# A change to a kernel

A Trainium2 kernel in Tile. Each change is traced through the code before it is run; then its result is given, and at the end why.

## The inputs

From the reference program:

~~~python
D_MODEL = 1024
BATCH = 1
SEQ = 256
DEPTH = 2
GRID_W = 64
CTX_LEN = 256
N_HEADS = 8
N_KV_HEADS = 2
HEAD_DIM = 128
Q_PER_KV = N_HEADS // N_KV_HEADS
ROPE_THETA = 10000.0
Q_BLOCK = 128
GLA_HEADS = 4
GLA_DK = D_MODEL // 2 // GLA_HEADS
GLA_DV = D_MODEL // GLA_HEADS
GLA_RANK = 16
GLA_TAU = 16.0
GLA_CHUNK = 64
CONV_CH = D_MODEL
CONV_WIDTH = 31
D_FF = -(-8 * D_MODEL // (3 * 256)) * 256
ALPHA = (2.0 * DEPTH) ** 0.25
BETA = (8.0 * DEPTH) ** -0.25
NORM_EPS = 1e-6
ATT_Q = N_HEADS * HEAD_DIM
ATT_KV = N_KV_HEADS * HEAD_DIM
GLA_K = GLA_HEADS * GLA_DK
GLA_V = GLA_HEADS * GLA_DV
N_BRANCH = 3
MEM_SPLITS = (ATT_KV, ATT_KV, GLA_K, GLA_V, 2 * GLA_RANK)
REST_SPLITS = (ATT_Q, GLA_K, GLA_V, 2 * CONV_CH, N_BRANCH * D_MODEL)
MEM_COLS = sum(MEM_SPLITS)
IN_COLS = MEM_COLS + sum(REST_SPLITS)
kernel_name = 'hybrid_gla_conformer_gqa_diffusion_trunk'
_drawn_inputs = setup_inputs
def setup_inputs(seed: int = 0) -> dict:
    key = jax.random.key(seed)
    ks = jax.random.split(key, 27)
    def nrm(i, shape, scale):
        return jax.random.normal(ks[i], shape, jnp.float32) * scale
    D = D_MODEL
    L = DEPTH
    return {
        'x': nrm(0, (BATCH, SEQ, D), 1.0),
        'c': nrm(1, (BATCH, D), 1.0),
        'ctx': nrm(2, (BATCH, CTX_LEN, D), 1.0),
        'c_ctx': nrm(3, (D,), 1.0),
        'w_ada': nrm(4, (L, D, 6 * D), 0.3 * D ** -0.5),
        'b_ada': nrm(5, (L, 6 * D), 0.02),
        'w_in': nrm(6, (L, D, IN_COLS), D ** -0.5),
        'q_norm': 1.0 + nrm(7, (L, HEAD_DIM), 0.02),
        'k_norm': 1.0 + nrm(8, (L, HEAD_DIM), 0.02),
        'w_att_o': nrm(9, (L, ATT_Q, D), ATT_Q ** -0.5),
        'gla_w_a2': nrm(10, (L, 2, GLA_RANK, GLA_K), GLA_RANK ** -0.5),
        'gla_b_a': nrm(11, (L, 2, GLA_K), 0.5),
        'gla_norm': 1.0 + nrm(12, (L, GLA_DV), 0.02),
        'w_gla_o': nrm(13, (L, GLA_V, D), GLA_V ** -0.5),
        'conv_w_dw': nrm(14, (L, CONV_WIDTH, 1, CONV_CH), CONV_WIDTH ** -0.5),
        'conv_b_dw': nrm(15, (L, CONV_CH), 0.02),
        'conv_ln_g': 1.0 + nrm(16, (L, CONV_CH), 0.02),
        'conv_ln_b': nrm(17, (L, CONV_CH), 0.02),
        'w_conv_o': nrm(18, (L, CONV_CH, D), CONV_CH ** -0.5),
        'w_out': nrm(19, (L, D, D), BETA * D ** -0.5),
        'ln1_g': 1.0 + nrm(20, (L, D), 0.02),
        'ln1_b': nrm(21, (L, D), 0.02),
        'w_ff_gate': nrm(22, (L, D, D_FF), D ** -0.5),
        'w_ff_up': nrm(23, (L, D, D_FF), D ** -0.5),
        'w_ff_down': nrm(24, (L, D_FF, D), BETA * D_FF ** -0.5),
        'ln2_g': 1.0 + nrm(25, (L, D), 0.02),
        'ln2_b': nrm(26, (L, D), 0.02),
    }
def setup_inputs(seed=0):
    import zlib
    import numpy as np
    out = dict(_drawn_inputs(seed))
    spreads = {}
    factors = {'ctx': 8.0,
     'c_ctx': 8.0,
     'b_ada': 6.691,
     'q_norm': 8.0,
     'k_norm': 8.0,
     'w_att_o': 7.242,
     'gla_w_a2': 8.0,
     'gla_b_a': 8.0,
     'gla_norm': 28.108,
     'conv_b_dw': 8.0,
     'conv_ln_g': 29.324,
     'conv_ln_b': 28.357}
    for name, (base, spread) in spreads.items():
        noise = np.random.default_rng([zlib.crc32(name.encode()), seed]).standard_normal(out[name].shape)
        drawn = base * np.exp(spread * noise) if base else spread * noise
        out[name] = jnp.asarray(drawn.astype(out[name].dtype))
    for name, factor in factors.items():
        out[name] = (out[name] * factor).astype(out[name].dtype)
    return out
~~~

## The kernel

This version passes the check below. Parts that the changes do not touch are left out, as marked.

~~~python
import math
import numpy as np
import concourse.bacc as bacc
import concourse.bass as bass
import concourse.tile as tile
from concourse import mybir
from concourse.bass_utils import run_bass_kernel_spmd
from concourse.masks import make_identity
F32 = mybir.dt.float32
F32R = mybir.dt.float32r
U8 = mybir.dt.uint8
BF16 = mybir.dt.bfloat16
AF = mybir.ActivationFunctionType
ALU = mybir.AluOpType
AX = mybir.AxisListType
DEPTH = 2
D = 1024
KC = 8
NH = 8
HD = 128
GH = 4
CW = 31
DFF = 2816
FC = DFF // 128
ALPHA = (2.0 * DEPTH) ** 0.25
EPS = 1e-6
QSCALE = 128 ** -0.5
CONV_LAG = (2500, 2500)
EVAC = 400
LATE = 80
NX_GLU, NX_FF = 2, 3
LEVELS = (1, 2, 4, 8, 16, 32, 64)
OFF = {1: 0, 2: 256, 4: 384, 8: 448, 16: 480, 32: 496, 64: 504, 128: 508}
NSUM = 510
FM_KG, FM_QG, FM_R, FM_GA, FM_GG, FM_GATE = 0, 4, 8, 16, 24, 32
C_TAP, C_CB, C_CG, C_CBETA, C_BA, C_GN, C_QN, C_KN, NCOL = 0, 248, 256, 264, 272, 280, 282, 283, 284
def cap(t, off, dims):
    a = t[:]
    return bass.AP(tensor=a.tensor, offset=a.offset + off, ap=[list(a.ap[0])] + [list(d) for d in dims])
def win(y, sel, off):
    return cap(y, sel.start * 271 + off, [[271, sel.stop - sel.start], [1, 256]])
class Trunk:
    BUFS = dict(hl=32, y=8, qt=8, kv=2, g=6, raw=5, whi=3, wlo=2, t4=4, tA=2, tB=4, pt=2, S=3, h1=3, sm=10, sa=8, sg=6, st=4,
                mc=4, cacc=1, jk=1)
    def __init__(self, nc, tc, I, O, pool, psum, cpool):
        self.nc, self.tc, self.I, self.O = nc, tc, I, O
        self.pool, self.psum, self.cpool = pool, psum, cpool
        self.n = 0
        self.fenced = self.lastmm = None
        self.bg = []
        self.ahead = 30
    def nm(self, s):
        self.n += 1
        return f"{s}_{self.n}"
    def T(self, tag, shape, dt=F32, name=None):
        return self.pool.tile(shape, dt, tag=tag, bufs=self.BUFS[tag], name=self.nm(name or tag))
    def pair(self, tag="hl"):
        return self.T(tag, [128, 512], F32R, name="hi"), self.T(tag, [128, 512], F32R, name="lo")
    def PS(self, tag, shape=(128, 512)):
        return self.psum.tile(list(shape), F32, tag=tag, bufs=dict(mm=4, tr=2, sd=2)[tag], name=self.nm(tag))
    def step(self, n=1):
        for _ in range(n):
            for g in self.bg[:2]:
                try:
                    next(g)
                except StopIteration:
                    self.bg.remove(g)
    def rstd(self, out, in_, mul, add, n, tag="sm"):
        nc = self.nc
        t = self.T(tag, [128, 4])
        if mul is None:
            nc.gpsimd.tensor_scalar(out=t[:, :n], in0=in_, scalar1=add, scalar2=None, op0=ALU.add)
        else:
            nc.gpsimd.tensor_scalar(out=t[:, :n], in0=in_, scalar1=mul, scalar2=add, op0=ALU.mult, op1=ALU.add)
        nc.gpsimd.tensor_tensor(out=out, in0=t[:, :n], in1=self.mhalf.to_broadcast([128, n]), op=ALU.pow)
    def split(self, hi, lo, src, eng=None):
        nc = self.nc
        nc.scalar.activation(out=hi, in_=src, func=AF.Copy)
        (eng or nc.vector).tensor_tensor(out=lo, in0=src, in1=hi.bitcast(F32), op=ALU.subtract)
    def wload(self, src, n=1024):
        nc, tc = self.nc, self.tc
        with tc.high_priority(offset=self.ahead):
            raw = self.T("raw", [128, 1024])
            nc.sync.dma_start(out=raw[:, :n], in_=src)
            hi = self.T("whi", [128, 1024], F32R)
            lo = self.T("wlo", [128, 1024], F32R)
            self.split(hi[:, :n], lo[:, :n], raw[:, :n])
        return hi, lo
    def wload_hl(self, src):
        nc = self.nc
        with self.tc.high_priority(offset=self.ahead):
            raw = self.T("raw", [128, 1024])
            nc.sync.dma_start(out=raw, in_=src)
            his, los = [], []
            for kk in range(2):
                hi, lo = self.pair()
                self.split(hi, lo, raw[:, kk * 512:(kk + 1) * 512])
                his.append(hi)
                los.append(lo)
        return his, los
    def evac(self):
        return self.tc.high_priority(offset=EVAC)
    def after(self, i, name):
        self.tc.add_manual_dep(i.ins, name, mybir.DependencyInfo(
            mybir.DependencyClass.NoSync, mybir.DependencyReason.DATA), reason="order")
    def mm(self, *a, **k):
        i = self.nc.tensor.matmul(*a, **k)
        if self.fenced is not None:
            self.after(i, self.fenced)
            self.fenced = None
        self.lastmm = i.ins.name
    def fence(self):
        self.fenced = self.lastmm
    def mm3(self, ps, w, xs, first, last):
        (wh, wl), (xh, xl) = w, xs
        mm = self.mm
        mm(ps, wh, xh, start=first, stop=False)
        mm(ps, wh, xl, start=False, stop=False)
        mm(ps, wl, xh, start=False, stop=last)
    def fm(self, src, ps, mov, m=128):
        hi, lo = self.wload(src, KC * m)
        for k in range(KC):
            s = slice(k * m, (k + 1) * m)
            self.mm3(ps, (hi[:, s], lo[:, s]), mov[k], k == 0, k == KC - 1)
    def tm(self, srcs, stat, tiles, tail, done, pre=None, ncol=512, deep=False):
        pss = [self.PS("mm") for _ in tiles]
        nk = 2 * len(srcs)
        mm = self.mm
        def part(i, t, j, hi, lo):
            o = pss[i][:, :ncol]
            for kk in range(2):
                k = 2 * j + kk
                s = slice(kk * ncol, (kk + 1) * ncol)
                wh, wl = (hi[kk], lo[kk]) if deep and j >= len(srcs) - tail else (hi[:, s], lo[:, s])
                xh, xl = stat(t, k)
                mm(o, xh, wh, start=(k == 0), stop=False)
                mm(o, xh, wl, start=False, stop=False)
                mm(o, xl, wh, start=False, stop=(k == nk - 1))
# ... lines 139 to 156 left out
    def consts(self):
        nc, I, cp = self.nc, self.I, self.cpool
        def C(name, shape, dt=F32):
            return cp.tile(shape, dt, name=name)
# ... lines 161 to 170 left out
        for g in range(2):
            nc.vector.tensor_reduce(out=self.sel[:, g:g + 1], in_=self.ident[:, 16 * g:128:32], op=ALU.add, axis=AX.X)
        self.sc = C("sc", [128, KC, 32])
        self.masks = C("masks", [128, len(LEVELS), 128], U8)
    def load_consts(self):
        nc, I = self.nc, self.I
        mf = self.T("t4", [128, len(LEVELS), 128], name="mf")
        nc.sync.dma_start(out=mf, in_=I["masks"])
        nc.vector.tensor_copy(self.masks, mf)
    def layer_consts(self, l):
        nc, I = self.nc, self.I
        cols = self.cpool.tile([128, NCOL], F32, tag="cols", bufs=1, name=self.nm("cols"))
        nc.sync.dma_start(out=cols, in_=I["cols"][l])
        for a, n in ((C_TAP, 8 * CW), (C_CG, 16), (C_GN, 2)):
            nc.vector.tensor_scalar(out=cols[:, a:a + n], in0=cols[:, a:a + n], scalar1=0.5, scalar2=None,
                                    op0=ALU.mult)
        self.col = cols
        qk = self.T("h1", [128, 2, 128], name="qk")
        nc.sync.dma_start(out=qk, in_=I["qknorm"][l].unsqueeze(0).to_broadcast([128, 2, 128]))
        cs = self.T("t4", [128, 2, 2, 128], name="cs")
# ... lines 191 to 197 left out
    def silu_c(self):
        nc = self.nc
        c = self.T("tB", [128, KC, 32])
        nc.sync.dma_start(out=c, in_=self.I["cc"])
        t = self.T("tB", [128, KC, 32])
        nc.scalar.activation(out=t, in_=c, func=AF.Tanh, scale=0.5)
        nc.vector.tensor_scalar(out=t, in0=t, scalar1=0.5, scalar2=0.5, op0=ALU.mult, op1=ALU.add)
        nc.vector.tensor_tensor(out=self.sc, in0=t, in1=c, op=ALU.mult)
    def ada_head(self, l, res):
        nc, I = self.nc, self.I
# ... lines 208 to 238 left out
    def ada_gen(self, l, r, res):
        nc, I = self.nc, self.I
        ps = self.PS("mm")
        for k in range(KC):
            for hf in range(2):
# ... lines 244 to 246 left out
                for g in range(2):
                    gg = 2 * hf + g
                    nc.tensor.matmul(ps[32 * gg:32 * gg + 32, :], self.sc[:, k, :], raw[:, g * 512:(g + 1) * 512],
                                     start=(k == 0), stop=(k == KC - 1))
            yield
        b = self.T("tB", [128, 512])
        nc.sync.dma_start(out=b, in_=I["b_ada"][l, r - 1])
        m = self.T("tB", [128, 512])
        nc.vector.tensor_tensor(out=m, in0=ps, in1=b, op=ALU.add)
        tr = self.PS("tr", (128, 4, 128))
        for t in range(4):
            nc.tensor.transpose(tr[:, t, :], m[:, t * 128:(t + 1) * 128], self.ident)
        mc = self.T("mc", [128, 32], name="modcol")
        for s in range(2):
# ... lines 261 to 263 left out
        if r == 2:
            for s in range(2):
                nc.vector.tensor_scalar(out=mc[:, s * 16:s * 16 + 8], in0=mc[:, s * 16:s * 16 + 8],
                                        scalar1=1.0, scalar2=None, op0=ALU.add)
        for s in range(2):
            for n in range(2):
                row = 32 * (n + 2 * (r - 1)) + 16 * s
                nc.sync.dma_start(out=self.grow[2 * l + r - 1][s:s + 1, n * 512:(n + 1) * 512], in_=m[row:row + 1, :])
        res[(l, r)] = mc
        yield
    def stats(self, st):
        nc = self.nc
        mv = self.T("sm", [128, 2])
        nc.vector.bn_aggr(out=mv, in_=st)
        rs = self.T("sm", [128, 1])
        self.rstd(rs, mv[:, 1:2], None, EPS, 1)
        return mv, rs
    def modulate(self, xn, s, shc, scc, h, col, ks=range(0, KC, 2)):
        nc = self.nc
        for k2 in ks:
            tr = self.PS("tr", (128, 2, 256))
            for kk in range(2):
                for t in range(2):
                    nc.tensor.transpose(tr[:, kk, t * 128:(t + 1) * 128],
                                        xn[t][(k2 + kk) // 4][:, (k2 + kk) % 4 * 128:((k2 + kk) % 4 + 1) * 128], self.ident)
            for kk in range(2):
                k = k2 + kk
                hi, lo = h(k)
                a = slice(col(k), col(k) + 256)
                t = self.T("h1", [128, 256], name="mt")
                for out in (hi[:, a], t):
                    nc.scalar.activation(out=out, in_=tr[:, kk, :], func=AF.Identity,
                                         scale=scc[:, k:k + 1], bias=shc[:, k:k + 1])
                nc.vector.tensor_tensor(out=lo[:, a], in0=t, in1=hi[:, a].bitcast(F32), op=ALU.subtract)
    def k_proc(self, t, ps, rope):
        nc = self.nc
        kn = self.T("h1", [128, 2, 128], name="kn")
        with self.evac():
            nc.scalar.activation(out=kn, in_=ps[:, :256].rearrange("p (v d) -> p v d", v=2), func=AF.Copy)
            nc.scalar.activation(out=self.v[:, t, :], in_=ps[:, 256:512], func=AF.Copy)
        ss = self.T("sm", [128, 2])
        for v in range(2):
# ... lines 306 to 309 left out
        if rope:
            kr = self.T("h1", [128, 2, 128], name="kr")
            self.roped(kn, kr, self.rope[1][:, t], 2, nc.gpsimd)
            kn = kr
        nc.vector.tensor_tensor(out=kn, in0=kn, in1=rk.unsqueeze(2).to_broadcast([128, 2, 128]), op=ALU.mult)
        with self.tc.high_priority(offset=-LATE):
            tr = self.PS("tr", (128, 2, 128))
            for v in range(2):
                nc.tensor.transpose(tr[:, v, :], kn[:, v, :], self.ident)
            nc.scalar.activation(out=self.kT[:, :, t * 128:(t + 1) * 128], in_=tr, func=AF.Copy,
                                 scale=1.0 if rope else self.col[:, C_KN:C_KN + 1])
    def roped(self, x, c, tab, n, eng):
        eng.tensor_tensor(out=c, in0=x, in1=tab[:, 0:1, :].to_broadcast([128, n, 128]), op=ALU.mult)
        eng.tensor_tensor(out=x, in0=x, in1=tab[:, 1:2, :].to_broadcast([128, n, 128]), op=ALU.mult)
        sw = x.rearrange("p n (i two) -> p n i two", two=2)
        cw = c.rearrange("p n (i two) -> p n i two", two=2)
        eng.tensor_tensor(out=cw, in0=cw, in1=sw[:, :, :, ::-1], op=ALU.add)
    def q_proc(self, t, n, ps, rope):
        nc = self.nc
        ss = self.T("sm", [128, 4])
        sc = self.cpool.tile([128, 4], F32, tag="qsc", bufs=16, name=self.nm("qsc"))
        pv = ps.rearrange("p (h d) -> p h d", h=4)
        qr = self.T("tB", [128, 4, 128], name="qr")
        with self.evac():
            for h in range(4):
# ... lines 335 to 338 left out
            else:
                nc.scalar.activation(out=qr, in_=pv, func=AF.Copy)
        self.rstd(sc, ss, None, HD * EPS, 4)
        qT = self.T("qt", [128, 4, 128], name="qT")
        with self.tc.high_priority(offset=-LATE):
            tr = self.PS("mm" if n else "tr", (128, 4, 128))
            for h in range(4):
                nc.tensor.transpose(tr[:, h, :], qr[:, h, :], self.ident)
            nc.scalar.activation(out=qT, in_=tr, func=AF.Copy, scale=1.0 if rope else self.col[:, C_QN:C_QN + 1])
        self.qT[(t, n)] = (qT, sc)
    def attend(self, st, n, oa, ntok):
# ... lines 350 to 353 left out
        P = {}
        def scores(hh, tt):
            qT, sc = self.qT[(2 * st + tt, n)]
            ps = self.PS("sd")
            nc.tensor.matmul(ps[:, :nk], qT[:, hh, :], self.kT[:, n, ko:512], start=True, stop=True)
            mx = self.T("sa", [128, 1])
            nc.vector.tensor_reduce(out=mx, in_=ps[:, :nk], op=ALU.max, axis=AX.X)
            nb = self.T("sa", [128, 1])
            nc.vector.scalar_tensor_tensor(out=nb, in0=mx, scalar=-1.0, in1=sc[:, hh:hh + 1],
                                           op0=ALU.mult, op1=ALU.mult)
            p = self.T("tA", [128, 512], name="P")
            sm = self.T("sa", [128, 1])
            nc.scalar.activation(out=p[:, :nk], in_=ps[:, :nk], func=AF.Exp, scale=sc[:, hh:hh + 1], bias=nb,
                                 accum_out=sm)
            ri = self.T("sa", [128, 1])
            nc.vector.reciprocal(out=ri, in_=sm)
            nc.vector.tensor_scalar(out=p[:, :nk], in0=p[:, :nk], scalar1=ri, scalar2=None, op0=ALU.mult)
            P[(hh, tt)] = p
        def values(hh, tt):
            h = 4 * n + hh
            t = 2 * st + tt
            p = P.pop((hh, tt))
            tr = self.PS("tr", (128, 4, 128))
            for c in range(nkc):
                nc.tensor.transpose(tr[:, c, :], p[:, c * 128:(c + 1) * 128], self.ident)
            pt = self.T("pt", [128, 4, 128], name="pt")
            nc.scalar.activation(out=pt[:, :nkc], in_=tr[:, :nkc, :], func=AF.Copy)
            po = self.PS("sd", (128, 128))
            for c in range(nkc):
                nc.tensor.matmul(po, self.v[:, ko // 128 + c, n * 128:(n + 1) * 128],
                                 pt[:, c, :], start=(c == 0), stop=(c == nkc - 1))
            cpg = 512 // ntok
            hi, lo = oa[h // cpg]
            a = (h % cpg) * 256 + t * 128
            self.split(hi[:, a:a + 128], lo[:, a:a + 128], po)
        units = [(hh, tt) for hh in range(4) for tt in range(2)]
        for i, u in enumerate(units + [None]):
            if u:
                scores(*u)
            if i:
                values(*units[i - 1])
            if i % 2 == 0 and i:
                yield
    def gla_prep(self, h):
        nc = self.nc
        ea = [self.T("tB", [128, 512], name="ea") for _ in range(2)]
        sums = [self.T("t4", [128, 2, NSUM], name="sums") for _ in range(2)]
        w2 = self.T("h1", [128, 2, 128], name="w2")
        nc.sync.dma_start(out=w2[:32], in_=self.I["w2"][self.l, h])
        for d in range(2):
            ps = self.PS("sd")
            nc.tensor.matmul(ps, w2[:32, d, :], self.glrT, start=True, stop=True)
            b = self.col[:, C_BA + d * 4 + h:C_BA + d * 4 + h + 1]
            nc.scalar.activation(out=ea[d], in_=ps, func=AF.Abs, bias=b)
            for s in range(2):
                nc.vector.tensor_scalar(out=sums[s][:, d, 0:256], in0=ps[:, s * 256:(s + 1) * 256], scalar1=b,
                                        scalar2=0.0, op0=ALU.add, op1=ALU.min)
        for d in range(2):
            nc.scalar.activation(out=ea[d], in_=ea[d], func=AF.Exp, scale=-1.0)
        for d in range(2):
            nc.scalar.activation(out=ea[d], in_=ea[d], func=AF.Ln, bias=1.0)
        for s in (1, 0):
            for d in range(2):
                g = sums[s][:, d, 0:256]
                nc.vector.tensor_tensor(out=g, in0=g, in1=ea[d][:, s * 256:(s + 1) * 256], op=ALU.subtract)
            for lev in LEVELS:
                a, n = OFF[lev], 256 // lev
                nc.vector.tensor_tensor(out=sums[s][:, :, a + n:a + n + n // 2], in0=sums[s][:, :, a:a + n:2],
                                        in1=sums[s][:, :, a + 1:a + n:2], op=ALU.add)
            nc.scalar.activation(out=sums[s], in_=sums[s], func=AF.Exp, scale=1.0 / 16)
        return sums
    def gla_head(self, h, kq, vg, og, last, me):
        nc = self.nc
        W = 256
        E = self.gla_prep(h)
        yield
        while self.bg[0] is not me[0]:
            yield
        X, at = {}, {}
        order = (1, 0)
        for s in order:
            X[s] = self.T("kv", [128, 4, W], name="X")
            nc.scalar.activation(out=cap(X[s], W, [[2 * W, 2], [1, W]]),
                                 in_=kq[s][:, 0:1, :].to_broadcast([128, 2, W]), func=AF.Copy)
            if last and s == 1:
                continue
            nc.vector.tensor_tensor(out=cap(X[s], 2 * W, [[-2 * W, 2], [1, W]]), in0=E[s][:, :, 0:W],
                                    in1=kq[s][:, 1:2, :].to_broadcast([128, 2, W]), op=ALU.mult)
            at[s] = self.T("h1", [128, 2, 128], name="at")
            ps = self.PS("sd", (128, 2, 128))
            for c in range(2):
                a = slice(c * 128, (c + 1) * 128)
                nc.tensor.matmul(ps[:, c, :], kq[s][:, 0, a], kq[s][:, 1, a], start=True, stop=True)
            nc.vector.scalar_tensor_tensor(out=at[s], in0=ps, scalar=2.0,
                                           in1=self.ident.unsqueeze(1).to_broadcast([128, 2, 128]),
                                           op0=ALU.mult, op1=ALU.mult)
        yield
        for i, lev in enumerate(LEVELS):
            nb = W // (2 * lev)
            for s in order:
                full = not (last and s == 1)
                if full:
# ... lines 456 to 461 left out
                    else:
                        kk = self.T("h1", [128, W], name="kk")
                        dk = [[2 * lev, nb], [2 * W + lev, 2], [1, lev]]
                        nc.scalar.activation(out=cap(kk, 0, [[2 * lev, nb], [lev, 2], [1, lev]]), in_=cap(X[s], W, dk),
                                             func=AF.Copy)
                    for c in range(2):
                        nc.tensor.matmul(ps[:, c, :], kk[:, c * 128:(c + 1) * 128], cap(X[s], c * 128, dims),
                                         start=True, stop=True)
                    nc.vector.copy_predicated(at[s], self.masks[:, i:i + 1, :].to_broadcast([128, 2, 128]), ps)
                o = OFF[lev]
# ... lines 472 to 487 left out
        S = {}
        for s in order:
            need = [(0, 0), (1, 1)] if s == 0 else [(0, 0), (0, 1), (1, 1), (1, 0)]
            tr = self.PS("tr", (128, 4, 128))
            for i, (d, c) in enumerate(need):
                nc.tensor.transpose(tr[:, i, :], X[s][:, 1 + 2 * d, c * 128:(c + 1) * 128], self.ident)
            kt = self.T("tB", [128, 4, 128], name="kt")
            nc.scalar.activation(out=kt[:, :len(need)], in_=tr[:, :len(need)], func=AF.Copy)
            before = {}
            if s == 0:
                before[(0, 0)], before[(1, 1)] = S[0], S[1]
            for r in range(len(need) // 2):
                up = self.PS("sd", (128, 2, 256))
                for d in range(2):
                    i = r if d == 0 else len(need) // 2 + r
                    c = need[i][1]
                    nc.tensor.matmul(up[:, d, :], kt[:, i, :], vg[s][:, c, :], start=True, stop=True)
                    new = self.T("S", [128, 256], name="S")
                    old = before.get((d, c))
                    if old is None:
                        nc.scalar.activation(out=new, in_=up[:, d, :], func=AF.Copy)
                    else:
                        e = E[s][:, d, NSUM - 2 + c:NSUM - 1 + c]
                        nc.vector.scalar_tensor_tensor(out=new, in0=old, scalar=e, in1=up[:, d, :],
                                                       op0=ALU.mult, op1=ALU.add)
                    nx = c + 1 if d == 0 else c - 1
                    if 0 <= nx < 2:
# ... lines 515 to 521 left out
            for c in range(2):
# ... lines 523 to 528 left out
                for i, (l, r) in enumerate(ops):
                    nc.tensor.matmul(ps[:, :256], l, r, start=(i == 0), stop=(i == len(ops) - 1))
                on = self.T("h1", [128, 256], name="on")
                ss = self.T("sg", [128, 1])
                nc.scalar.activation(out=on, in_=ps[:, :256], func=AF.Square, accum_out=ss)
                rs = self.T("sg", [128, 1])
                self.rstd(rs, ss, 1.0 / 256, EPS, 1, "sg")
                nc.scalar.activation(out=on, in_=ps[:, :256], func=AF.Copy, scale=rs)
                for e in range(2):
                    nc.tensor.transpose(tr[:, e, c, :], on[:, e * 128:(e + 1) * 128], self.ident)
            for e in range(2):
                o = og[2 * h + e] if not last else og[h]
                a = slice(s * W, (s + 1) * W) if not last else slice(e * W, (e + 1) * W)
                nc.scalar.activation(out=o[:, a], in_=tr[:, e].rearrange("p c t -> p (c t)"), func=AF.Copy,
                                     scale=self.col[:, C_GN + e:C_GN + e + 1])
            yield
    def conv_gen(self, ys, grp, ntok, hl):
# ... lines 546 to 548 left out
        for ci in range(cpg):
            k = grp * cpg + ci
            tap = lambda t: self.col[:, C_TAP + k * CW + t:C_TAP + k * CW + t + 1]
            cb = self.col[:, C_CB + k:C_CB + k + 1]
            sel = slice(0, 2) if cpg == 1 else slice(ci, ci + 1)
            n = 2 if cpg == 1 else 1
            acc = self.T("cacc", [128, n, 256], name="acc")
            nc.vector.tensor_scalar(out=acc, in0=win(y, sel, 0), scalar1=tap(0), scalar2=cb,
                                    op0=ALU.mult, op1=ALU.add)
            order = [t for t in range(1, CW) if t != 15] + [15]
            for i, t in enumerate(order):
# ... lines 560 to 570 left out
    def csum_v(self, ntok):
        return self.csum.rearrange("p (s t) -> p s t", t=256)[:, :ntok // 256, :]
# ... lines 573 to 629 left out
    def post_load(self, t, xsrc, tags):
        u = [self.T(g, [128, 512], name="u") for g in tags]
        for n in range(2):
            self.nc.sync.dma_start(out=u[n], in_=xsrc[t][:, n * 512:(n + 1) * 512])
        return u, self.T("st", [128, 2, 6])
    def post_a(self, us, n, ps, fs, gate):
        nc = self.nc
        u, st = us
        nc.vector.scalar_tensor_tensor(out=ps, in0=ps, scalar=fs, in1=gate[:, n * 512:(n + 1) * 512],
                                       op0=ALU.mult, op1=ALU.mult)
        nc.vector.scalar_tensor_tensor(out=u[n], in0=u[n], scalar=ALPHA, in1=ps, op0=ALU.mult, op1=ALU.add)
        nc.vector.bn_stats(out=st[:, n, :], in_=u[n])
# ... lines 642 to 663 left out
    def out_phase(self, srcs, stat, tiles, fs, l, lni, xsrc, xdst, nxt, hook):
        nc, I = self.nc, self.I
# ... lines 666 to 670 left out
        for st in range(len(tiles) // 2):
            ts = tiles[2 * st:2 * st + 2]
            gate = self.T("t4", [128, 1024], name="gate")
            nc.sync.dma_start(out=gate, in_=self.grow[2 * l + lni][st:st + 1, :].to_broadcast([128, 1024]))
            tags = ("qt", "qt", "qt", "qt") if lni == 0 else ("tA", "tA", "pt", "pt")
            us = {t: self.post_load(t, xsrc, tags[2 * i:2 * i + 2]) for i, t in enumerate(ts)}
            for n in range(2):
                def done(i, t, ps):
                    self.post_a(us[t], n, ps, fs, gate)
                    if n == 1:
                        self.post_b(t, us[t], ln, xdst, nxt, "g" if st == 0 and lni == 0 else "tB")
                deep = n == 1 and len(tiles) == 2
                self.tm(srcs[n], stat, ts, tail=4 if deep else 2, done=done, deep=deep)
                if st == 1 and n == 0:
                    hook()
    def run(self):
        nc, tc, I, O = self.nc, self.tc, self.I, self.O
# ... lines 688 to 691 left out
        for t in range(4):
# ... lines 693 to 697 left out
            for n in range(2):
                nc.sync.dma_start(out=x[n], in_=I["x"][t][:, n * 512:(n + 1) * 512])
                nc.vector.bn_stats(out=st[:, n, :], in_=x[n])
            mv, rs = self.stats(st)
# ... lines 702 to 714 left out
    def mixer_in(self, l, xn, mod):
        h = [self.pair() for _ in range(KC)]
        mc = mod.pop((l, 0))
        def prep(s, ks=range(0, KC, 2)):
            self.modulate([xn[2 * s], xn[2 * s + 1]], s, mc[:, s * 16:s * 16 + 8],
                          mc[:, s * 16 + 8:s * 16 + 16], lambda k: h[k], lambda k: s * 256, ks)
        return h, prep
    def layer(self, l, xn, mod, x0, x1, x2, mgd):
        nc, tc, I = self.nc, self.tc, self.I
        last = l == DEPTH - 1
        tiles = [0, 1] if last else [0, 1, 2, 3]
# ... lines 726 to 732 left out
        def step(n=1):
            if ada:
                try:
                    next(ada[0])
                except StopIteration:
                    ada.pop(0)
            self.step(n)
        def movs(units):
            return [(units[k // cpg][0][:, (k % cpg) * ntok:(k % cpg + 1) * ntok],
                     units[k // cpg][1][:, (k % cpg) * ntok:(k % cpg + 1) * ntok])
                    for k in range(len(units) * cpg)]
        def group(src, g, mov, sl=None):
            ps = self.PS("mm")
            for ci in range(cpg):
                if sl is None:
                    self.fm(src(g * cpg + ci), ps[:, ci * ntok:(ci + 1) * ntok], mov)
                else:
                    self.fm(src(g * cpg + ci), ps[:, sl], [(a[:, sl], b[:, sl]) for a, b in mov])
                step()
            return ps
        def staged(first, total, prep, body):
            for st in range(2):
                if st:
                    prep(st)
                for g in range(first):
                    sl = slice(st * 256, st * 256 + 256)
                    body(g, sl, sl)
            for g in range(first, total):
                body(g, slice(0, 512), None)
# ... lines 762 to 768 left out
        self.csum = self.cpool.tile([128, 512], F32, tag="csum", bufs=1, name=self.nm("csum"))
        def glu(g, sl, only):
            pg = group(wfm(FM_GG), g, hx, only)
            ss = slice(sl.start // 256, sl.stop // 256)
            v = lambda t: t.rearrange("p (s t) -> p s t", t=256)[:, ss, :]
            if len(ys) <= g:
                y = self.T("y", [128, 557], name="y")
                nc.gpsimd.memset(cap(y, 0, [[271, 3], [1, 15]]), 0.0)
                ys.append(y)
            yv = win(ys[g], ss, 15)
            with self.evac():
                nc.scalar.activation(out=yv, in_=v(pg), func=AF.Tanh, scale=0.5)
            pa = group(wfm(FM_GA), g, hx, only)
            with self.evac():
                nc.vector.scalar_tensor_tensor(out=yv, in0=yv, scalar=1.0, in1=v(pa), op0=ALU.add, op1=ALU.mult)
            if sl.stop == 512:
                with tc.high_priority(offset=-CONV_LAG[l]):
                    for _ in self.conv_gen(ys, g, ntok, hl_cv):
                        pass
        attn = []
        def kv(pre=None):
            self.kT = self.T("kv", [128, 2, 512], name="kT")
            self.v = self.T("kv", [128, 4, 256], name="v")
            self.tm([I["wkv"][l, j] for j in range(4)], stat, [0, 1, 2, 3], tail=1 if pre else 2,
                    done=lambda i, t, ps: self.k_proc(t, ps, t < 2), pre=pre)
        def start(j):
            for s in range(2):
                prep1(s, (2 * j,))
            for _ in range(5):
                next(self.ada0, None)
        def qkv():
            if last:
                prep1(1)
                kv()
            for n in range(2):
                self.tm([I["wq"][l, n, j] for j in range(4)], stat, tiles, tail=2,
                        done=lambda i, t, ps: self.q_proc(t, n, ps, t < 2))
                for st in range(ntok // 256):
                    a = self.attend(st, n, oa, ntok)
                    self.bg.append(a)
                    attn.append(a)
        self.qT = {}
        oa = [pair() for _ in range(ng)]
        if l == 0:
            kv(start)
            self.ahead = 3000
            self.load_consts()
        for g in range(ng):
            if g == NX_GLU:
                qkv()
            glu(g, slice(0, 512), None)
        pg = self.PS("mm")
        self.fm(I["wglr"][l], pg[:32, :], h, m=32)
        self.glrT = self.cpool.tile([32, 512], F32, tag="glrT", bufs=1, name=self.nm("glrT"))
        nc.scalar.activation(out=self.glrT, in_=pg[:32, :], func=AF.Copy)
        og = [self.T("qt", [128, 512], name="og") for _ in range(ng)]
        heads = []
        def gla_in(hd):
            self.fence()
            kq = [self.T("g", [128, 2, 256], name="kq") for s in range(2)]
            vg = [self.T("g", [128, 2, 256], name="vg") for s in range(2)]
            ps = self.PS("mm")
            self.fm(I["wfm"][l, FM_KG + hd], ps, h)
            for s in range(2):
                with self.evac():
                    nc.scalar.activation(out=kq[s][:, 0, :], in_=ps[:, s * 256:(s + 1) * 256], func=AF.Copy)
            step()
            ps = self.PS("mm")
            self.fm(I["wfm"][l, FM_QG + hd], ps[:, :ntok], hx)
            for s in range(ntok // 256):
                with self.evac():
                    nc.scalar.activation(out=kq[s][:, 1, :], in_=ps[:, s * 256:(s + 1) * 256], func=AF.Copy, scale=QSCALE)
            step()
            ws = [self.wload(I["wvg"][l, hd, j]) for j in range(2)]
            for t in range(4):
                ps = self.PS("mm", (128, 256))
                for k in range(KC):
                    hi, lo = ws[k // 4]
                    s = slice(k % 4 * 256, (k % 4 + 1) * 256)
                    xh, xl = stat(t, k)
                    self.mm(ps, xh, hi[:, s], start=(k == 0), stop=False)
                    self.mm(ps, xh, lo[:, s], start=False, stop=False)
                    self.mm(ps, xl, hi[:, s], start=False, stop=(k == KC - 1))
                with self.evac():
                    nc.scalar.activation(out=vg[t // 2][:, t % 2, :], in_=ps, func=AF.Copy)
                if t % 2:
                    step()
            me = []
            g = self.gla_head(hd, kq, vg, og, last, me)
            me.append(g)
            self.bg.append(g)
            heads.append(g)
        gla_in(0)
        def branch(i, src, wy, gates, mid=None):
            mov = movs(src)
            out = []
            for g in range(ng):
                if mid and g == ng // 2:
                    mid()
                if gates is None:
                    pg = group(wfm(FM_GATE + 8 * (0, 2, 1)[i]), g, hx)
                    th = self.T("tA", [128, 512], name="tg")
                    with self.evac():
                        nc.scalar.activation(out=th, in_=pg, func=AF.Tanh, scale=0.5)
                else:
                    th = gates[g]
                if i:
                    old = self.T("pt", [128, 512], name="mgold")
                    nc.sync.dma_start(out=old, in_=mgd[i - 1][g])
                py = group(lambda c: I["wbr"][l, wy, c], g, mov)
                p = self.T("tB", [128, 512], name="mgp")
                with self.evac():
                    nc.vector.scalar_tensor_tensor(out=p, in0=th, scalar=1.0, in1=py, op0=ALU.add, op1=ALU.mult)
                if i:
                    nc.gpsimd.tensor_tensor(out=p, in0=p, in1=old, op=ALU.add)
                if i < 2:
                    nc.sync.dma_start(out=mgd[i][g], in_=p)
                else:
                    hi, lo = pair()
# ... lines 888 to 890 left out
        def finish(gens):
            while any(g in self.bg for g in gens):
                self.step()
# ... lines 894 to 899 left out
        def mid():
            finish(heads[:1])
            gla_in(2)
        branch(0, oa, 0, None, mid)
        sg, ogs = [], []
        def gates():
            for g in range(ng):
                pg = group(wfm(FM_GATE + 8), g, hx)
                th = self.T("y", [128, 557], name="sg")
                tv = cap(th, 0, [[1, 512]])
                with self.evac():
                    nc.scalar.activation(out=tv, in_=pg, func=AF.Tanh, scale=0.5)
                sg.append(tv)
        def outs():
            for g in range(ng):
                pr = group(wfm(FM_R), g, hx)
                t = self.T("hl" if last else "tA", [128, 512], name="rs")
                with self.evac():
                    nc.scalar.activation(out=t, in_=pr, func=AF.Tanh, scale=0.5)
                    nc.vector.scalar_tensor_tensor(out=t, in0=t, scalar=1.0, in1=pr, op0=ALU.add, op1=ALU.mult)
                ogs.append(t)
                if not last:
                    gated(g)
        def gated(g):
            t = ogs[g]
            nc.vector.tensor_tensor(out=t, in0=t, in1=og[g], op=ALU.mult)
            ogs[g] = pair()
            self.split(*ogs[g], t)
# ... lines 928 to 948 left out
        def tok(units):
            def f(t, k):
                o = (k % cpg) * ntok + t * 128
                return units[k // cpg][0][:, o:o + 128], units[k // cpg][1][:, o:o + 128]
            return f
# ... lines 954 to 956 left out
        def prep2(s):
            if not h2:
                h2.extend(pair() for _ in range(ng))
            self.modulate([xm.pop(2 * s), xm.pop(2 * s + 1)], s, mc[:, s * 16 + 8:s * 16 + 16],
                          mc2[:, s * 16:s * 16 + 8], lambda k: h2[k // cpg],
                          lambda k: (k % cpg) * ntok + s * 256)
# ... lines 963 to 970 left out
        def ffn(g, sl, only):
            pg = group(lambda c: I["wff"][l, 0, c], g, mov, only)
            th = self.T("tA", [128, 512], name="fth")
            nc.scalar.activation(out=th[:, sl], in_=pg[:, sl], func=AF.Tanh, scale=0.5)
            nc.vector.scalar_tensor_tensor(out=th[:, sl], in0=th[:, sl], scalar=1.0, in1=pg[:, sl], op0=ALU.add,
                                           op1=ALU.mult)
            pu = group(lambda c: I["wff"][l, 1, c], g, mov, only)
# ... lines 978 to 993 left out
            hi, lo = act[g]
            self.split(hi[:, sl], lo[:, sl], th[:, sl])
        if last:
            for g in range(FC // cpg):
                ffn(g, slice(0, 512), None)
        else:
            staged(NX_FF, FC // cpg, prep2, ffn)
        while ada:
            step()
        def next_in():
            self.nexth = self.mixer_in(l + 1, xn, mod)
            self.nexth[1](0)
        self.out_phase([[I["wdown"][l, n, j] for j in range(FC // 2)] for n in range(2)], tok(act), tiles, 0.5,
                       l, 1, x1, x2, None if last else xn, next_in)
def rope_tables():
    t = np.arange(256)
    row = (t // 64).astype(np.float32)
    col = (t % 64).astype(np.float32)
    inv = (np.float32(10000.0) ** (-np.arange(0, 64, 2, dtype=np.float32) / np.float32(64))).astype(np.float32)
    ang = np.concatenate([row[:, None] * inv, col[:, None] * inv], axis=-1).astype(np.float32)
    c, s = np.cos(ang).astype(np.float32), np.sin(ang).astype(np.float32)
    ce = np.repeat(c, 2, axis=1)
    se = np.stack([s, -s], axis=-1).reshape(256, 128)
    cs = np.stack([ce, se], axis=1).reshape(2, 128, 2, 128)
    return np.ascontiguousarray(cs.transpose(1, 0, 2, 3))
def level_masks():
    j = np.arange(128)[:, None]
    i = np.arange(128)[None, :]
    m = [((j // (2 * s) == i // (2 * s)) & (j // s != i // s)) for s in LEVELS]
    return np.ascontiguousarray(np.stack(m, axis=1).astype(np.float32))
def pack(x, c, ctx, c_ctx, w_ada, b_ada, w_in, q_norm, k_norm, w_att_o, gla_w_a2, gla_b_a, gla_norm, w_gla_o,
         conv_w_dw, conv_b_dw, conv_ln_g, conv_ln_b, w_conv_o, w_out, ln1_g, ln1_b, w_ff_gate, w_ff_up, w_ff_down,
         ln2_g, ln2_b):
    L = DEPTH
    f = lambda a: np.ascontiguousarray(a)
    def fmaj(w, m=128):
        l, k, n = w.shape
        return f(w.reshape(l, k // 128, 128, n // m, m).transpose(0, 3, 2, 1, 4).reshape(l, n // m, 128, k // 128 * m))
    def tmaj(w, n=512):
        l, k, nn = w.shape
        kk = 1024 // n
        return f(w.reshape(l, k // (128 * kk), kk, 128, nn // n, n).transpose(0, 4, 1, 3, 2, 5)
                 .reshape(l, nn // n, k // (128 * kk), 128, 1024))
    col = lambda a, n: a.reshape(L, n, 128).transpose(0, 2, 1)
    taps = conv_w_dw.reshape(L, CW, 8, 128).transpose(0, 3, 2, 1).reshape(L, 128, 8 * CW)
    cols = np.concatenate([
        taps, col(conv_b_dw, 8), col(conv_ln_g, 8), col(conv_ln_b, 8),
        gla_b_a.reshape(L, 2, 4, 128).transpose(0, 3, 1, 2).reshape(L, 128, 8),
        col(gla_norm, 2), q_norm.reshape(L, 128, 1), k_norm.reshape(L, 128, 1)], axis=2)
    w2 = np.zeros((L, 4, 32, 2, 128), np.float32)
    a2 = gla_w_a2.reshape(L, 2, 16, 4, 128).transpose(1, 0, 3, 2, 4)
    w2[:, :, :16, 0], w2[:, :, 16:, 1] = a2[0], a2[1]
    cc = np.concatenate([np.broadcast_to(a.reshape(8, 128).T[:, :, None], (128, 8, 16)) for a in (c, c_ctx)], axis=2)
    w0 = f(w_ada[:, :, :2048].reshape(L, 4, 2, 128, 2, 4, 256).transpose(0, 5, 1, 3, 2, 4, 6).reshape(L, 4, 4, 128, 1024))
    b0 = f(np.broadcast_to(b_ada[:, :2048].reshape(L, 1, 2, 8, 128).transpose(0, 4, 1, 2, 3), (L, 128, 2, 2, 8)))
    b = np.broadcast_to(b_ada.reshape(L, 3, 4, 1, 512), (L, 3, 4, 32, 512)).reshape(L, 3, 128, 512)
    fm_cols = np.concatenate([np.arange(512, 1024), np.arange(3104, 3616), np.arange(3616, 4640),
                              np.arange(4640, 5664), np.arange(5664, 6688), np.arange(6688, 9760)])
    return {
        "x": f(np.concatenate([x[0], ctx[0]], axis=0).reshape(4, 128, D)),
        "cc": f(cc), "w_ada": f(w_ada[:, :, 2048:]), "w_ada0": w0, "b0": b0, "b_ada": f(b[:, 1:]),
        "masks": level_masks(), "cossin": rope_tables(), "cols": f(cols), "w2": w2,
        "qknorm": f(np.stack([q_norm, k_norm], axis=1)),
        "lnrows": f(np.stack([ln1_g, ln1_b, ln2_g, ln2_b], axis=1)),
        "wfm": fmaj(w_in[:, :, fm_cols]),
        "wkv": tmaj(w_in[:, :, 0:512])[:, 0], "wvg": tmaj(w_in[:, :, 1024:2048], 256),
        "wglr": fmaj(w_in[:, :, 2048:2080], 32)[:, 0], "wq": tmaj(w_in[:, :, 2080:3104]),
        "wbr": f(np.stack([fmaj(w_att_o), fmaj(w_gla_o), fmaj(w_conv_o)], axis=1)),
        "wout": tmaj(w_out), "wff": f(np.stack([fmaj(w_ff_gate), fmaj(w_ff_up)], axis=1)), "wdown": tmaj(w_ff_down),
    }
def kernel(**inputs):
    arrays = pack(**{k: np.asarray(v) for k, v in inputs.items()})
    nc = bacc.Bacc("TRN2", target_bir_lowering=False, num_devices=1)
    I = {k: nc.dram_tensor("in_" + k, a.shape, mybir.dt.from_np(a.dtype), kind="ExternalInput").ap()
         for k, a in arrays.items()}
    O = {"out": nc.dram_tensor("out_x", (2, 128, D), F32, kind="ExternalOutput").ap()}
    with tile.TileContext(nc) as tc:
        with tc.tile_pool(name="cp", bufs=1) as cpool, tc.tile_pool(name="sb", bufs=1) as pool, \
                tc.tile_pool(name="ps", bufs=1, space=bass.MemoryType.PSUM) as psum:
            Trunk(nc, tc, I, O, pool, psum, cpool).run()
    r = run_bass_kernel_spmd(nc, [{"in_" + k: a for k, a in arrays.items()}], core_ids=[0])
    return r.results[0]["out_x"].reshape(1, 256, D)
~~~

## The check

Each version is built for the chip and then run in the instruction-level simulator with its race detector on. The run must end, and the outputs must be finite and agree with the reference within bounds. A version can fail by a data race, a semaphore race, a deadlock, NaN or inf, wrong values, a read of memory that it has not written, or a refusal by the build. The simulator fills memory that was never written with NaN and refuses most reads of bytes that still belong to an earlier tile. Tile gives a tile its slot at its first write; tiles of one tag take their slots in the order in which the code first writes them, while other ready work may be reordered; a deadlock over slots is found when the kernel is built.

## Change 1, to the kernel above

~~~diff
--- before.py
+++ after.py
@@ -26,14 +26,14 @@
 EPS = 1e-6
 QSCALE = 128 ** -0.5
 CONV_LAG = (2500, 2500)
-EVAC = 400
-LATE = 80
+EVAC = 800
+LATE = 40
 NX_GLU, NX_FF = 2, 3
 LEVELS = (1, 2, 4, 8, 16, 32, 64)
 OFF = {1: 0, 2: 256, 4: 384, 8: 448, 16: 480, 32: 496, 64: 504, 128: 508}
 NSUM = 510
 FM_KG, FM_QG, FM_R, FM_GA, FM_GG, FM_GATE = 0, 4, 8, 16, 24, 32
-C_TAP, C_CB, C_CG, C_CBETA, C_BA, C_GN, C_QN, C_KN, NCOL = 0, 248, 256, 264, 272, 280, 282, 283, 284
+C_TAP, C_CB, C_CG, C_CBETA, C_BA, C_GN, C_QN, C_KN, C_M1, C_M2, NCOL = 0, 248, 256, 264, 272, 280, 282, 283, 284, 285, 286
 def cap(t, off, dims):
     a = t[:]
     return bass.AP(tensor=a.tensor, offset=a.offset + off, ap=[list(a.ap[0])] + [list(d) for d in dims])
@@ -398,11 +398,15 @@
         nc = self.nc
         ea = [self.T("tB", [128, 512], name="ea") for _ in range(2)]
         sums = [self.T("t4", [128, 2, NSUM], name="sums") for _ in range(2)]
-        w2 = self.T("h1", [128, 2, 128], name="w2")
-        nc.sync.dma_start(out=w2[:32], in_=self.I["w2"][self.l, h])
+        w = self.T("h1", [128, 2, 128], name="w2raw")
+        nc.sync.dma_start(out=w[:, 0, :], in_=self.I["w2"][self.l, h])
+        nc.scalar.activation(out=w[:, 1, :].bitcast(F32R), in_=w[:, 0, :], func=AF.Copy)
+        w2 = self.T("S", [128, 256], F32R, name="w2")
+        nc.vector.scalar_tensor_tensor(out=w2[:, :128], in0=w[:, 1, :], scalar=self.col[:, C_M1:C_M1 + 1],
+                                       in1=w[:, 0, :], op0=ALU.mult, op1=ALU.add)
         for d in range(2):
             ps = self.PS("sd")
-            nc.tensor.matmul(ps, w2[:32, d, :], self.glrT, start=True, stop=True)
+            nc.tensor.matmul(ps, w2[64 * d:64 * d + 64, :128], self.glrT[64 * d:64 * d + 64, :], start=True, stop=True)
             b = self.col[:, C_BA + d * 4 + h:C_BA + d * 4 + h + 1]
             nc.scalar.activation(out=ea[d], in_=ps, func=AF.Abs, bias=b)
             for s in range(2):
@@ -818,9 +822,12 @@
                 qkv()
             glu(g, slice(0, 512), None)
         pg = self.PS("mm")
-        self.fm(I["wglr"][l], pg[:32, :], h, m=32)
-        self.glrT = self.cpool.tile([32, 512], F32, tag="glrT", bufs=1, name=self.nm("glrT"))
-        nc.scalar.activation(out=self.glrT, in_=pg[:32, :], func=AF.Copy)
+        self.fm(I["wglr"][l], pg, h)
+        self.glrT = self.cpool.tile([128, 512], F32R, tag="glrT", bufs=1, name=self.nm("glrT"))
+        gh = self.T("tB", [128, 512], name="glrh")
+        nc.scalar.activation(out=gh.bitcast(F32R), in_=pg, func=AF.Copy)
+        nc.vector.scalar_tensor_tensor(out=self.glrT, in0=gh, scalar=self.col[:, C_M2:C_M2 + 1], in1=pg,
+                                       op0=ALU.mult, op1=ALU.add)
         og = [self.T("qt", [128, 512], name="og") for _ in range(ng)]
         heads = []
         def gla_in(hd):
@@ -1036,13 +1043,16 @@
                  .reshape(l, nn // n, k // (128 * kk), 128, 1024))
     col = lambda a, n: a.reshape(L, n, 128).transpose(0, 2, 1)
     taps = conv_w_dw.reshape(L, CW, 8, 128).transpose(0, 3, 2, 1).reshape(L, 128, 8 * CW)
+    row = np.arange(128) % 64
+    lows = np.broadcast_to(-np.stack([row // 16 == 1, row // 32 == 1], axis=1).astype(np.float32), (L, 128, 2))
     cols = np.concatenate([
         taps, col(conv_b_dw, 8), col(conv_ln_g, 8), col(conv_ln_b, 8),
         gla_b_a.reshape(L, 2, 4, 128).transpose(0, 3, 1, 2).reshape(L, 128, 8),
-        col(gla_norm, 2), q_norm.reshape(L, 128, 1), k_norm.reshape(L, 128, 1)], axis=2)
-    w2 = np.zeros((L, 4, 32, 2, 128), np.float32)
-    a2 = gla_w_a2.reshape(L, 2, 16, 4, 128).transpose(1, 0, 3, 2, 4)
-    w2[:, :, :16, 0], w2[:, :, 16:, 1] = a2[0], a2[1]
+        col(gla_norm, 2), q_norm.reshape(L, 128, 1), k_norm.reshape(L, 128, 1), lows], axis=2)
+    w2 = np.zeros((L, 4, 2, 4, 16, 128), np.float32)
+    w2[:, :, :, :3] = gla_w_a2.reshape(L, 2, 16, 4, 128).transpose(0, 3, 1, 2, 4)[:, :, :, None]
+    w2 = w2.reshape(L, 4, 128, 128)
+    glr = np.concatenate([2048 + 16 * d + np.arange(16) for d in (0, 0, 0, 0, 1, 1, 1, 1)])
     cc = np.concatenate([np.broadcast_to(a.reshape(8, 128).T[:, :, None], (128, 8, 16)) for a in (c, c_ctx)], axis=2)
     w0 = f(w_ada[:, :, :2048].reshape(L, 4, 2, 128, 2, 4, 256).transpose(0, 5, 1, 3, 2, 4, 6).reshape(L, 4, 4, 128, 1024))
     b0 = f(np.broadcast_to(b_ada[:, :2048].reshape(L, 1, 2, 8, 128).transpose(0, 4, 1, 2, 3), (L, 128, 2, 2, 8)))
@@ -1057,7 +1067,7 @@
         "lnrows": f(np.stack([ln1_g, ln1_b, ln2_g, ln2_b], axis=1)),
         "wfm": fmaj(w_in[:, :, fm_cols]),
         "wkv": tmaj(w_in[:, :, 0:512])[:, 0], "wvg": tmaj(w_in[:, :, 1024:2048], 256),
-        "wglr": fmaj(w_in[:, :, 2048:2080], 32)[:, 0], "wq": tmaj(w_in[:, :, 2080:3104]),
+        "wglr": fmaj(w_in[:, :, glr])[:, 0], "wq": tmaj(w_in[:, :, 2080:3104]),
         "wbr": f(np.stack([fmaj(w_att_o), fmaj(w_gla_o), fmaj(w_conv_o)], axis=1)),
         "wout": tmaj(w_out), "wff": f(np.stack([fmaj(w_ff_gate), fmaj(w_ff_up)], axis=1)), "wdown": tmaj(w_ff_down),
     }
~~~

### Trace

1. The diff, hunk by hunk.
 - `EVAC` 400→800 and `LATE` 80→40: priority offsets only.
 - `C_M1=284, C_M2=285, NCOL=286`: the `cols` tile and `in_cols` gain two columns.
 - `gla_prep`: `w` (tag h1, [128,2,128] F32) takes the DMA and a rounded copy. `w2` moves to tag S as [128,256] F32R. The matmuls take K=64 at partitions 0 and 64, into tag sd.
 - `layer`: `pg` fills 128 partitions of its mm bank. `glrT` becomes [128,512] F32R, and `gh` (tag tB) is new.
 - `pack`: `lows`, the `w2` layout, `glr` and `wglr`.

2. Do the priorities alter a result or close a slot cycle? `evac()` and `high_priority(offset=-LATE)` only order ready instructions. Tiles of one tag still get slots in code order, so the holders in front of the earliest unissued instruction are always code-earlier tiles. If the code order itself fits the slots, that instruction can go at any priority. The question reduces to whether the new tiles fit in code order (steps 8 and 9).

3. Column offsets. The concatenation is 248 taps, 8 (to 256), 8 (264), 8 (272), 8 for `gla_b_a` (280), 2 (282), 1 (283), 1 (284), 2 (286). `lows` therefore lands at 284 and 285 and matches the names. The halving loop covers 0..247, 256..271 and 280..281, so the masks stay -1 or -0. The tile uses `NCOL` and the DMA takes all of `I["cols"][l]`, so both sides have 286 columns. Growth is 8 bytes per partition.

4. Mask values. `row = arange(128) % 64`. Column 0 is -1 where row//16 == 1, partitions 16..31 and 80..95. Column 1 is -1 where row//32 == 1, partitions 32..63 and 96..127. `.astype` binds before the minus, so booleans are never negated. Elsewhere the value is -0.0, and x*(-0.0)+y gives y for finite x.

5. Weight layout. `gla_w_a2` (L,2,16,512) becomes (L,2,16,4,128), transposed to (L,h,d,r,128), with `None` at axis 3: (L,4,2,1,16,128). The target `w2[:, :, :, :3]` is (L,4,2,3,16,128), so it broadcasts. After the reshape the row is 64d+16g+r, and group 3 is zero. `I["w2"][l,h]` is [128,128], equal to `w[:, 0, :]`.
 `glr` lists 2048..2063 four times and then 2064..2079 four times, 128 columns. The memory splits 256+256+512+1024 end at 2048, and d=0 comes first, as in the old file. `fmaj(...)[:,0]` gives (L,128,1024), and `self.fm(..., m=128)` loads 1024 columns and slices k*128. `pg` is written over all 128 partitions.

6. Are the split products right? Take d=0.
 - Partitions 0..15: w2 = round(w), glrT = round(g), giving wh·gh.
 - Partitions 16..31: w2 = w-hi(w), glrT = round(g), giving wl·gh.
 - Partitions 32..47: w2 = round(w), glrT = g-hi(g), giving wh·gl.
 - Partitions 48..63: w2 = 0, giving 0·gl, and gl is finite because `gh` and `pg` are both fully written.
 The sum is the three-product form that `mm3` uses; only wl·gl is dropped. Partitions 64..127 repeat it for d=1. The subtracted hi is rounded by ScalarE while the stationary hi is rounded on the VectorE output. Would a different rounding matter? `split` already has VectorE write F32R results and ScalarE write hi. The Trainium skill does not give the rounding of float32r, and the forecast takes both writers to round to the same format.

7. Operand legality. `w[:, 1, :].bitcast(F32R)` is a ScalarE output in SBUF, and `bitcast` is already used on slices and on whole tiles. In the w2 instruction both tensor inputs and the scalar start at partition 0 in SBUF, so the quadrant hazard of VectorE does not arise. In the glrT instruction only `pg` is in PSUM, within the limit of one PSUM tensor input. Both matmul operands are written as F32R, never merely relabelled. For d=1, `w2[64:128, :128]` and `glrT[64:128, :]` start together at partition 64, a permitted row position with K=64. The output is [128,512] fp32, exactly one bank.
 Can the two row tiles collide in a bank? The Trainium skill's PSUM page warns of two different row tiles writing one bank at once. Here each d makes its own `self.PS("sd")` tile, and live tiles hold separate banks. If d=1 takes d=0's bank later, that follows the release, after the Abs and both min reads. In both cases the hazard is absent.

8. Slots of S. `BUFS` gives three. `w2` is allocated, written and read by two matmuls, all inside `gla_prep`, which has no yield. Could prep run while another head holds three states? `step` advances `bg[:2]`, so head 1's prep can fall on a yield of head 0. Before the state section head 0 holds no S tile. The visible yield at the end of s=1 leaves `S[0]` and `S[1]`, two tiles, so `w2` takes the third and frees it before control returns. The handling of states in the update loop is partly left out, so a yield inside it cannot be excluded; the printed yields leave room.
 The w2 matmuls also need sd banks. Their earlier tiles are finished by code already emitted, since `scores`, `values` and each `up` are consumed before a yield as far as printed.

9. Slots of tB and h1. `gh` is written once and read once, before `og`, so it frees without anything later. Four tB slots are present; earlier holders such as `qr` are ended by transposes already emitted. conv_gen and conv_fin are left out in part, but `ea` already asked for two tB slots shortly afterwards, more than the one of `gh`. `w` replaces the old `w2` in h1 and frees after one VectorE instruction rather than after two matmuls, so h1 pressure falls.

10. Unwritten or stale bytes. `w2[:, 128:256]` is never written, but every read is `:128`. `w[:, 0, :]` is filled on 128 partitions by the DMA before the copy, and both halves precede the w2 instruction. `gh` is full width. `glrT` is assigned before `gla_in(0)`, so every prep sees a fully written tile; in layer 1 the single slot waits for layer 0's matmuls. `pg` is read by ScalarE and then VectorE. The second depends on `gh`, so the two reads of that bank are ordered.

11. Space. `glrT` on 32 partitions already reserved 2 KiB on every partition, so its size is unchanged. `gh`, `w` and `w2` use existing slots, each within its tag's maximum: tB 2048 bytes, h1 1024, S 1024. Only `cols` grows, by 8 bytes before padding.

12. Weighing. Shapes, column indices, the masks and the three-product sum all agree, and each new operand is written before its read. The riskiest new access is the S slot of `w2` beside another head's states; what closes it is that both matmuls on `w2[64 * d:64 * d + 64, :128]` are issued before `gla_prep` returns, with two states at the visible yield. Remaining doubt lies in the omitted state lines (D) and in builder acceptance of float32r at row position 64 (H). The forecast is a pass.

Verdict before the run: it passes the check (chance of passing: 80 in 100).

### Result

The version passed the check.

## Why change 1 passed

A near version deadlocked:

~~~text
DeadlockException: Deadlock detected!
Tile cols_2180_10350 (needed by I-10351, InstDMACopy from kernel.py::183) is waiting for a slot of tag 'cols' of pool 'cp' (bufs=1); all of that tag's slots are held by cols_36_175.
Tile X_838_3592 (needed by I-3593, InstActivation from kernel.py::440) is waiting for a slot of tag 'kv' of pool 'sb' (bufs=2); all of that tag's slots are held by X_711_2969, X_714_2977.
Tile w2_761_3240 (needed by I-3241, InstTensorScalarPtr from kernel.py::405) is waiting for a slot of tag 'h1' of pool 'sb' (bufs=3); all of that tag's slots are held by at_712_2972, at_715_2980, w2raw_760_3237.
[cut]
~~~

From that version to this one:

~~~diff
--- before.py
+++ after.py
@@ -27,6 +27,6 @@
 QSCALE = 128 ** -0.5
 CONV_LAG = (2500, 2500)
-EVAC = 400
-LATE = 80
+EVAC = 800
+LATE = 40
 NX_GLU, NX_FF = 2, 3
 LEVELS = (1, 2, 4, 8, 16, 32, 64)
@@ -402,5 +402,5 @@
         nc.sync.dma_start(out=w[:, 0, :], in_=self.I["w2"][self.l, h])
         nc.scalar.activation(out=w[:, 1, :].bitcast(F32R), in_=w[:, 0, :], func=AF.Copy)
-        w2 = self.T("h1", [128, 256], F32R, name="w2")
+        w2 = self.T("S", [128, 256], F32R, name="w2")
         nc.vector.scalar_tensor_tensor(out=w2[:, :128], in0=w[:, 1, :], scalar=self.col[:, C_M1:C_M1 + 1],
                                        in1=w[:, 0, :], op0=ALU.mult, op1=ALU.add)
~~~

The tightest place is the new second buffer in `gla_prep`. While a head of layer 0 sits at the yields of its level section it keeps two `at` tiles of tag `h1`, one for each `s` in `order` (in the last layer `s == 1` makes none), and `h1=3` leaves one slot. The next head's prep takes that slot with `w`. The scaled weights need another buffer while `w` is still live, because the `scalar_tensor_tensor` reads `w[:, 1, :]` and `w[:, 0, :]` as it writes `w2`. The line that keeps this right is `w2 = self.T("S", [128, 256], F32R, name="w2")`: it draws on `S=3`, so `h1` has to supply only `w`, as it supplied only the old `w2`.

The near version had `self.T("h1", [128, 256], F32R, name="w2")`. Its message shows the result: `w2_761_3240` waits for `h1`, held by `at_712_2972`, `at_715_2980` and `w2raw_760_3237`. The last cannot be released before the instruction that writes `w2`. The `at` tiles likely wait for their head's later instructions, which come after the prep in code order; the printed message is cut. The `kv` and `cols` waits in it are likely consequences. The near version also differs in `EVAC` and `LATE`; priorities do not change the order in which one tag's tiles are first written, so they likely play no part.

On a chip. No chip run of this version is shown, and a pass in the simulator leaves that open.

The trace in hindsight. The forecast was right, but the deciding place was treated only in passing. Step 8 found that another head's prep can run at a yield and counted `S`, which is the check that matters. Step 9 is false in "h1 pressure falls": the count in prep is one `h1` tile before and after, and with two `at` tiles of the other head all three slots are full in both versions. It never counted the `at` tiles, so it missed why `w2` had to leave `h1`. Step 2's condition, that the code order itself fits the slots, is what the near version does not meet. Steps 8 and 9 rested partly on left-out state, conv and `q_proc` lines. The pass settles the doubts of step 12 over `S` slots and over the build accepting float32r at partition 64, and step 7's bank question for the simulator only.

To carry over. When a change to one of several interleaved generators adds a tile that must be live together with another, count that tag's slots including the tiles which a suspended generator still holds at its yield.
